# A change to a kernel

A Trainium2 kernel in Tile. Each change is traced through the code before it is run; then its result is given, and at the end why.

## The inputs

From the reference program:

~~~python
D_MODEL = 1024
BATCH = 1
SEQ = 512
DEPTH = 2
DEC_BATCH = 8
DEC_SEQ = 4
PAST_LEN = 2048
PAGE_SIZE = 128
N_META = 16
N_A_LAYERS = DEPTH // 2
N_B_LAYERS = DEPTH - N_A_LAYERS
RW_HEAD = 64
RW_HEADS = D_MODEL // RW_HEAD
RW_DECAY_LORA = 64
RW_A_LORA = 64
RW_GATE_LORA = 128
GN_EPS = 64e-5
MLA_HEADS = D_MODEL // 128
QK_NOPE = 128
QK_ROPE = 64
V_HEAD = 128
KV_RANK = D_MODEL // 4
Q_RANK = 3 * D_MODEL // 8
ROPE_BASE = 10000.0
Q_BLOCK = 128
ATTN_SCALE = (QK_NOPE + QK_ROPE) ** -0.5
D_FF = 4 * D_MODEL
NORM_EPS = 1e-6
kernel_name = 'rwkv7_mla_yoco_decode_step'
~~~

The reference program's inputs, by name, type and shape:

~~~text
x_prompt: float32 [1, 512, 1024]
x_sample: float32 [8, 4, 1024]
state_wkv: float32 [1, 8, 16, 64, 64]
state_shift: float32 [1, 8, 1024]
cache_latent: float32 [160, 128, 256]
cache_krope: float32 [160, 128, 64]
page_table: int32 [8, 16]
meta_tokens: float32 [16, 1024]
rw_mu: float32 [1, 6, 1024]
rw_wr: float32 [1, 1024, 1024]
rw_wk: float32 [1, 1024, 1024]
rw_wv: float32 [1, 1024, 1024]
rw_wo: float32 [1, 1024, 1024]
rw_w0: float32 [1, 1024]
rw_w1: float32 [1, 1024, 64]
rw_w2: float32 [1, 64, 1024]
rw_a0: float32 [1, 1024]
rw_a1: float32 [1, 1024, 64]
rw_a2: float32 [1, 64, 1024]
rw_g1: float32 [1, 1024, 128]
rw_g2: float32 [1, 128, 1024]
rw_kk: float32 [1, 1024]
rw_ka: float32 [1, 1024]
rw_rk: float32 [1, 16, 64]
rw_lnx_g: float32 [1, 1024]
rw_lnx_b: float32 [1, 1024]
norm_mix: float32 [2, 1024]
norm_ffn: float32 [2, 1024]
ffn_up: float32 [2, 1024, 4096]
ffn_down: float32 [2, 4096, 1024]
kv_norm: float32 [1024]
w_dkv: float32 [1024, 256]
lat_norm: float32 [256]
w_kr: float32 [1024, 64]
w_uk: float32 [256, 8, 128]
w_uv: float32 [256, 8, 128]
w_dq: float32 [1, 1024, 384]
q_norm: float32 [1, 384]
w_uq: float32 [1, 384, 8, 192]
w_o_mla: float32 [1, 1024, 1024]
norm_final: float32 [1024]
~~~

## The kernel

This version passes the check below. Parts that the changes do not touch are left out, as marked.

~~~python
import math
from contextlib import ExitStack, contextmanager
import numpy as np
import concourse.bass as bass
import concourse.tile as tile
from concourse import mybir
F32 = mybir.dt.float32
F32R = mybir.dt.float32r
I32 = mybir.dt.int32
BF16 = mybir.dt.bfloat16
AF = mybir.ActivationFunctionType
ALU = mybir.AluOpType
AX = mybir.AxisListType
PSUM = bass.MemoryType.PSUM
DRAM = bass.MemoryType.DRAM
D = 1024
KT = 8
NMETA = 16
SEQ = 512
TP = SEQ + NMETA
DB = 8
DT = 4
TS = DB * DT
T = TP + TS
TH = T // 2
TA = 256
TPAD = 576
NCH = 9
C = 64
H = 16
NP = 8
NPAGE = 16
PAGE = 128
PAST = NPAGE * PAGE
NH = 8
RANK = 256
QR = 384
ROPE = 64
N1 = TP - NMETA + TS
N1H = N1 // 2
ATTN_SCALE = 192 ** -0.5
DECAY_C = math.exp(-0.5)
NORM_EPS = 1e-6
GN_EPS = 64e-5
VECS = ["mu0", "mu1", "mu2", "mu3", "mu4", "mu5", "w0", "a0", "kk", "ka", "rk", "lng", "lnb",
        "mix0", "mix1", "ffn0", "ffn1", "kvn", "fin"]
VI = {n: i for i, n in enumerate(VECS)}
def _fm(v):
    return np.ascontiguousarray(v.reshape(-1, 128).T)
def _wchunks(w, width=128):
    k, m = w.shape
    return w.reshape(k // 128, 128, m // width, width).transpose(2, 1, 0, 3).reshape(m // width, 128, -1)
def _consts():
# ... lines 54 to 66 left out
    same = (seq[:, None] == seq[None, :]) & (s[:, None] < 48) & (s[None, :] < 48)
# ... lines 68 to 70 left out
    c["seqm"] = np.concatenate([sm, sm], 0).astype(np.float32)
    d0 = np.ones((TPAD,), np.float32)
    d0[np.arange(0, 512, 64)] = 0
    d0[512] = 0
    d0[np.arange(528, 560, 4)] = 0
    d0[560:] = 0
    c["d0"] = np.broadcast_to(d0, (128, TPAD))
    return c
def _consts_mla():
# ... lines 80 to 82 left out
    pos = np.concatenate([np.arange(TP), np.tile(PAST + np.arange(DT), DB)]).astype(np.float32)
    ang = (pos[:, None] * inv[None, :]).astype(np.float32).astype(np.float64)
    c["cos"] = np.tile(np.cos(ang).T.astype(np.float32), (4, 1))
    c["sin"] = np.tile(np.sin(ang).T.astype(np.float32), (4, 1))
# ... lines 87 to 93 left out
def _masks_mla():
    q = np.arange(128)
    causal = np.where(q[None, :] <= q[:, None], 0.0, -1e30)
    own = np.zeros((2, 128, 32))
    for g in range(2):
        for r in range(128):
            b, t = 4 * g + r // 32, r % 4
            for k in range(32):
                own[g, r, k] = 0.0 if (k // 4 == b and k % 4 <= t) else -1e30
    m = np.concatenate([np.eye(128), causal, own[0], own[1]], 1)
    return m.astype(mybir.dt.np(BF16))
CONSTS = _consts()
COFF = {}
# ... lines 107 to 110 left out
CW = _o
def lay_out(a):
# ... lines 113 to 144 left out
    ch += f1
    r["wall"] = np.ascontiguousarray(np.concatenate(ch, 0))
    lora = np.concatenate([a["rw_w1"][0], a["rw_a1"][0], a["rw_g1"][0]], 1)
    r["lora1"] = np.ascontiguousarray(lora.reshape(2, 4, 128, 256).transpose(0, 2, 1, 3)).reshape(2, 128, 1024)
    r["lora2"] = np.ascontiguousarray(_wchunks(np.concatenate([a["rw_w2"][0], a["rw_a2"][0]], 0)))
    r["lorag"] = np.ascontiguousarray(_wchunks(a["rw_g2"][0]))
    st = a["state_wkv"][0].reshape(DB, NP, 2, 64, 64)
    r["state"] = np.ascontiguousarray(st.transpose(2, 4, 1, 0, 3)).reshape(128, NP, DB, 64)
    r["qng"] = _fm(a["q_norm"][0])
    r["latg"] = _fm(a["lat_norm"])
# ... lines 155 to 165 left out
    r["pt"] = np.ascontiguousarray(pt.reshape(1, -1))
    r["ptr"] = np.ascontiguousarray(np.repeat(pt.reshape(DB * NPAGE // 2, 2), 64, axis=1).T)
    r["g128"] = np.arange(128).astype(np.int32).reshape(128, 1)
    r["g64"] = (np.arange(128) % 64).astype(np.int32).reshape(128, 1)
    return r
OUT_SHAPES = {
    "o_shift": (128, KT, 9),
    "o_wkvp": (128, NP, 64),
    "o_wkvs": (128, NP, DB, 64),
    "o_lat": (128, 2, T),
    "o_kr": (64, T),
    "o_y": (128, KT, N1),
}
class Kern:
    NA, NB, NS, NM, NC = 21, 10, 9, 36, 22
    EARLY = 2
    wide = TPAD
    ORDER = ["B0 P R C0 P D-1 A1 P E0 P"] * NP
    def __init__(self, tc, I, O):
        self.tc, self.nc, self.I, self.O = tc, tc.nc, I, O
        self.es = ExitStack()
        P = lambda **k: self.es.enter_context(tc.tile_pool(**k))
        self.cp = P(name="cp", bufs=1)
        self.wp = P(name="wp", bufs=2)
        self.ps = P(name="ps", bufs=2, space=PSUM)
        self.dr = P(name="dr", bufs=1, space=DRAM)
        self.xp = P(name="xp", bufs=1)
        self.wq, self.wi, self.pumps = [], 0, []
        r8 = lambda i: list(range(i, i + 8))
        up, dn = [r8(32), r8(40), r8(56), r8(72)], [r8(48), r8(64), r8(80), r8(88)]
# ... lines 196 to 199 left out
        rk, nxt = [8], dict(R=9)
        for p in range(NP):
            for o in self.ORDER[p].split():
                if o in nxt and nxt[o] < 16:
                    rk.append(nxt[o])
                    nxt[o] += 1
                elif o == "B0":
                    rk.append(16 + p)
        self.wseq = r8(0) + rk + list(range(24, 28)) + wo1 + early + wo1 + early + late
        self.wseq += range(96, I["wall"].shape[0])
        self.nw = len(self.wseq)
        self.npage = I["latT"].shape[0]
    def a(self, name, shape=None, dt=F32):
        return self.ap_.tile(shape or [128, self.wide], dt, tag="a", name=name)
    def b(self, name, shape):
        return self.bq_.tile(shape, F32, tag="b", name=name, bufs=self.nb)
    def s(self, name):
        return self.ap_.tile([128, 2, 64], F32, tag="s", name=name, bufs=self.NS)
    def ring(self, tag, name, shape, bufs, pool=None):
        return (pool or self.rp).tile(shape, F32, tag=tag, name=name, bufs=bufs)
    def f2(self, name, shape, dt=F32R):
        t = self.bq_.tile([shape[0], 2] + shape[1:], dt, tag="b", name=name, bufs=self.nb)
        return t[:, 0], t[:, 1]
    def q(self, st, name, shape):
        return self.a(name, shape) if st else self.ring("r", name, shape, NP)
    def xr(self, name, shape):
        return self.ring("x", name, shape, 2 * KT)
    def pt(self, p, name, shape=None):
        return self.a(name, shape)
    def keep(self, name, shape=None):
        return self.xp.tile(shape or [128, T], F32, tag="keep", name=name, bufs=KT)
    def c(self, name, shape=None, dt=F32):
        if self.cp_ is None:
            return self.a(name, shape, dt)
        return self.cp_.tile(shape or [128, self.wide], dt, tag="c", name=name)
    def pool(self, name, bufs=1, side=None):
        e = ExitStack()
        return e.enter_context(self.tc.tile_pool(name=name, bufs=bufs, side=side, reuse_waits="tile")), e
    def mm(self, n=TH):
        t = self.ps.tile([128, 1024], F32, tag="mm", name="mm", bufs=2)
        return t.rearrange("p (h n) -> p h n", n=512)[:, :, :n]
    def sm(self):
        return self.ps.tile([128, 512], F32, tag="sm", name="sm", bufs=4)
    def prefetch(self, keep=None):
        if self.wi >= self.nw:
            return
        nc, i = self.nc, self.wi
        self.wi += 1
        raw = self.wp.tile([128, 1024], F32, tag="raw", name=f"raw{i}", bufs=2)
        nc.sync.dma_start(raw, self.I["wall"][self.wseq[i]])
        tile = keep or (lambda n: self.wp.tile([128, 1024], F32R, tag=n, name=f"{n}{i}"))
        hi, lo = tile("whi"), tile("wlo")
        nc.scalar.copy(hi, raw)
        nc.vector.tensor_sub(lo, raw, hi.bitcast(F32))
        self.wq.append((hi, lo))
    def next_w(self, width=128, used=1024):
        while not self.wq:
            self.prefetch()
        hi, lo = self.wq.pop(0)
        self.prefetch()
        return tuple(t[:, :used].rearrange("p (k m) -> p k m", m=width) for t in (hi, lo))
    def mm3(self, v, w, xs, off, n, first=True, last=True):
        nc = self.nc
        wh, wl = w
        for k, (xh, xl) in enumerate(xs):
            for e, (wt, xt) in enumerate(((wh, xh), (wh, xl), (wl, xh))):
                for h in range(2):
                    nc.tensor.matmul(v[:, h, :], wt[:, k, :], xt[:, off + h * n: off + (h + 1) * n],
                                     start=(first and k == 0 and e == 0), stop=(last and k == len(xs) - 1 and e == 2))
    def pmul(self, out, a, b):
        self.nc.gpsimd.tensor_mul(out, a, b)
    def mmk(self, v, w, xs):
        wh, wl = w
        for k, (xh, xl) in enumerate(xs):
            for e, (wt, xt) in enumerate(((wh, xh), (wh, xl), (wl, xh))):
                self.nc.tensor.matmul(v, wt[:, k, :], xt, start=(k == 0 and e == 0), stop=(k == len(xs) - 1 and e == 2))
    def mmf(self, v, lhs, rhs, n, start=True, stop=True):
        for h in range(2):
            self.nc.tensor.matmul(v[:, h, :], lhs, rhs[:, h * n:(h + 1) * n], start=start, stop=stop)
    def vec(self, name, k):
        i = VI[name] * KT + k
        return self.vecs[:, i:i + 1]
    def vecall(self, name):
        return self.vecs[:, VI[name] * KT:(VI[name] + 1) * KT]
    def low(self):
        tc = self.tc
        @contextmanager
        def lane():
            old = tc.cur_priority
            tc.cur_priority = self.lane
            yield
            self.lane = tc.cur_priority
            tc.cur_priority = old
        return lane()
    def pump(self, n):
        while n > 0 and self.pumps:
            try:
                next(self.pumps[0])
                n -= 1
            except StopIteration:
                self.pumps.pop(0)
    def split(self, hi, lo, src, gain=None):
        nc = self.nc
        if gain is None:
            nc.scalar.copy(hi, src)
            nc.vector.tensor_sub(lo, src, hi.bitcast(F32))
        else:
            nc.scalar.activation(hi, src, AF.Copy, scale=gain)
            nc.vector.scalar_tensor_tensor(lo, src, gain, hi.bitcast(F32), ALU.mult, ALU.subtract)
    def rsqrt(self, out, psv, scale, bias, power=-0.5):
        nc = self.nc
        nc.scalar.activation(out.rearrange("p (h n) -> p h n", h=2), psv, AF.Ln, scale=scale, bias=bias)
        nc.scalar.activation(out, out, AF.Exp, scale=power)
    def setup(self):
        nc, cp, I = self.nc, self.cp, self.I
        nc.scalar.preload_act_table_set("natural_log_exp_and_others")
        self.vecs = cp.tile([128, len(VECS) * KT], F32, name="vecs")
        self.cst = cp.tile([128, CW], F32, name="cst")
# ... lines 318 to 326 left out
        self.eps = cp.tile([128, 3], F32, name="eps")
# ... lines 328 to 330 left out
        self.neg = cp.tile([128, 3 * KT], F32, name="neg")
# ... lines 332 to 334 left out
    def rwkv(self):
        nc, tc, I, O, dr = self.nc, self.tc, self.I, self.O, self.dr
# ... lines 337 to 341 left out
        W_D = dr.tile([NCH, 128, H, 128], F32, name="W_D")
        R_D = dr.tile([NCH, 128, NP, 64], F32, name="R_D")
        AK_D = dr.tile([NCH, 128, H, 64], F32, name="AK_D")
        V_D = dr.tile([NCH, 128, NP, 64], F32, name="V_D")
        VF_D = dr.tile([NP, 128, T], F32, name="VF_D")
        BV_D = dr.tile([NP, 128, T], F32, name="BV_D")
        A_D = dr.tile([2, 2, 4, 8, 64, 64], F32, name="A_D")
        At_D = dr.tile([2, 8, 64, 64], F32, name="At_D")
        X_D = [dr.tile([2, 2, 4, 8, 32, 32], F32, name=f"X_D{i}") for i in range(2)]
        XT_D = [dr.tile([2, 4, 8, 32, 32], F32, name=f"XT_D{i}") for i in range(2)]
        X16_D = dr.tile([3, 2, 8, 16, 16], F32, name="X16_D")
        LE = self.cp.tile([128, NP, 17], F32, name="LE")
        self.nb = self.NB
        self.bq_, self.bqsk = self.pool("bq")
        self.rp, rsk = self.pool("rp", side="right")
        l1 = []
        rstd = self.a("rstd")
        sho = self.a("sho", [128, KT, 9])
        xn, xx = self.xin, [self.a(f"xx{k}") for k in range(KT)]
        shf = self.a("shf", [128, KT, DB])
        nc.scalar.dma_start(shf, I["shift"])
        def pair(name, k):
            return tuple(self.rp.tile([128, T], F32R, tag="x", name=f"{name}{i}{k}", bufs=2 * KT) for i in "hl")
        def mix(m, k, a=0, b=T, t=None):
            t = self.a(f"mx{m}_{k}") if t is None else t
            nc.vector.scalar_tensor_tensor(t[:, a:b], xx[k][:, a:b], self.vec(f"mu{m}", k), xn[k][:, a:b], ALU.mult, ALU.add)
            return t
        def mixs(m, k, hl, a=0, b=T):
            t = mix(m, k, a, b, None if m == 3 else self.ring("r", f"mx{m}{k}", [128, TPAD], NP))
            self.split(hl[0][:, a:b], hl[1][:, a:b], t[:, a:b])
        xv = [pair("xv", k) for k in range(KT)]
        V = [self.a(f"V{p}") for p in range(NP)]
        spans = (slice(0, TA), slice(TA, T))
        for s in spans:
            q = self.sm()
            n = s.stop - s.start
            for k in range(KT):
                sq = self.a("sq")
                if s.start:
                    nc.gpsimd.tensor_mul(sq[:, s], xn[k][:, s], xn[k][:, s])
                else:
                    nc.scalar.square(sq[:, s], xn[k][:, s])
                nc.tensor.matmul(q[:, :n], cst["ones"], sq[:, s], start=(k == 0), stop=(k == KT - 1))
            nc.scalar.activation(rstd[:, s], q[:, :n], AF.Ln, scale=1.0 / D, bias=self.eps[:, 0:1])
            nc.scalar.activation(rstd[:, s], rstd[:, s], AF.Exp, scale=-0.5)
        held = lambda n: self.bq_.tile([128, 1024], F32R, tag="b", name=n, bufs=self.nb)
        for i in range(4):
            self.prefetch(held)
        wv = [tuple(t.rearrange("p (k m) -> p k m", m=512) for t in self.wq.pop(0)) for i in range(4)]
        def values(acc, w, k, i):
            xh, xl = xv[k]
            s = spans[i]
            for p in range(4):
                for e, (wt, xt) in enumerate(((w[0], xh), (w[0], xl), (w[1], xh))):
                    nc.tensor.matmul(acc[p][i], wt[:, k % 2, 128 * p:128 * p + 128], xt[:, s], start=(k == 0 and e == 0), stop=(k == KT - 1 and e == 2))
        def accs():
            acc = []
            for p in range(2):
                t = self.ps.tile([128, 1024], F32, tag="mm", name="mm", bufs=2)
                acc.append((t[:, 0:TA], t[:, 512:512 + T - TA]))
            return acc + [(self.sm()[:, :TA], self.sm()[:, :T - TA]) for p in range(2)]
        def leave(acc, half, i):
            for p in range(4):
                (nc.scalar.copy if p % 2 else nc.vector.tensor_copy)(V[4 * half + p][:, spans[i]], acc[p][i])
        acc = accs()
        for i, s in enumerate(spans):
            a, b = s.start, s.stop
            for k in range(KT):
                xk, d = xn[k], xx[k]
                nc.vector.scalar_tensor_tensor(xk[:, s], xk[:, s], self.vec("mix0", k), rstd[:, s], ALU.mult, ALU.mult)
                eng = nc.vector if a == 0 and k < 3 else nc.gpsimd
                lo = max(a, 1)
                eng.tensor_sub(d[:, lo:b], xk[:, lo - 1:b - 1], xk[:, lo:b])
                if a == 0:
                    nc.scalar.mul(d[:, 0:1], xk[:, 0:1], -1.0)
                else:
                    nc.gpsimd.tensor_sub(d[:, TP:T:DT], shf[:, k, :], xk[:, TP:T:DT])
                    nc.scalar.copy(sho[:, k, :], xk[:, TP - 1:T:DT])
                mixs(3, k, xv[k], a, b)
                values(acc, wv[k // 2], k, i)
            leave(acc, 0, i)
        for i in range(2):
            t = self.b(f"l1_{i}", [128, 4, 256])
            nc.sync.dma_start(t.rearrange("p k n -> p (k n)"), I["lora1"][i])
            l1.append(t)
        lm = []
        acc = accs()
        self.prefetch()
        for j in range(4):
            w = self.next_w(512)
            for k in (2 * j, 2 * j + 1):
                t = self.b(f"lm{k}", [128, 2, T])
                lm.append((mix(1, k, t=self.ring("r", f"lw{k}", [128, TPAD], NP)), mix(4, k, t=t[:, 0]), mix(5, k, t=t[:, 1])))
            for k in (2 * j, 2 * j + 1):
                for i in range(2):
                    values(acc, w, k, i)
        for i in range(2):
            leave(acc, 1, i)
        nc.gpsimd.dma_start(O["o_shift"], sho)
        hw, hg = self.a("hw"), self.a("hg")
        va, vg = self.mm(), self.mm()
        for k in range(KT):
            l = l1[k // 4][:, k % 4, :]
            st = dict(start=(k == 0), stop=(k == KT - 1))
            fw, fa, fg = lm[k]
            for h in range(2):
# ... lines 448 to 451 left out
        th = nc.scalar.activation(hv(hw)[0:64], va[0:64], AF.Tanh)
        with tc.issue_after(th.ins):
            nc.scalar.preload_act_table_set("natural_log_exp_and_others")
        nc.scalar.copy(hv(hw)[64:128], va[64:128])
        nc.scalar.activation(hv(hg), vg, AF.Exp, scale=-1.0)
        nc.scalar.activation(hg[:, :T], hg[:, :T], AF.Ln, bias=1.0)
        nc.scalar.activation(hg[:, :T], hg[:, :T], AF.Exp, scale=-1.0)
        def v_out(p):
# ... lines 460 to 463 left out
            for w0, wn in ((0, 4), (4, 4), (8, 2)):
                q = self.sm()
                for w in range(wn):
                    a, b = max(w0 + w - 1, 0) * 64, min(w0 + w + 1, NCH) * 64
                    rows = slice(64, 128) if w0 + w == 0 else slice(0, b - a)
                    if w0 + w == 0:
                        nc.tensor.matmul(q[rows, 0:128], lhsT=v[:, a:b], rhs=ident, start=True, stop=True)
                    else:
                        nc.tensor.transpose(q[rows, w * 128:(w + 1) * 128], v[:, a:b], ident)
                qv = q.rearrange("p (w n) -> p w n", n=128)
                up = min(w0 + wn, NCH) - w0
                nc.vector.tensor_copy(vt[64:128, w0:w0 + up, :], qv[64:128, 0:up, 0:64])
                lo = max(w0, 1)
                nc.scalar.copy(vt[0:64, lo - 1:w0 + wn - 1, :], qv[0:64, lo - w0:wn, 64:128])
            nc.gpsimd.dma_start(V_D[:, :, p, :].rearrange("c t v -> t c v"), vt)
        xr, xk = [], []
        for k in range(KT):
            xr.append(pair("xr", k))
            mixs(0, k, xr[k])
            v_out(k)
        for k in range(KT):
            xk.append((self.xp.tile([128, T], F32R, tag="keep", name=f"xkh{k}", bufs=KT), self.a(f"xkl{k}", dt=F32R)))
            mixs(2, k, (xk[k][0], xk[k][1][:, :T]))
        def inverse(st):
            N = [self.q(st, f"N{st}{i}", [128, 16, 32]) for i in range(2)]
            X = self.b(f"X{st}", [128, 32, 32])
# ... lines 490 to 504 left out
            XT = self.b(f"XT{st}", [128, 32, 32])[0:64]
# ... lines 506 to 508 left out
        def inverse_tail():
            t = self.a("N16")
            N = t[0:48, 0:256].rearrange("p (a b) -> p a b", b=16)
            t = self.a("X16")
            X = t[0:48, 0:256].rearrange("p (a b) -> p a b", b=16)
# ... lines 514 to 531 left out
        G = [dict() for _ in range(NP)]
        rr = [None] * NP
        def sigm(rows, lw2, bias, out_bias, t):
            z = self.mm()
            for h in range(2):
                nc.tensor.matmul(z[:, h, :], lw2[rows], hw[rows, h * TH:(h + 1) * TH], start=True, stop=True)
            nc.scalar.activation(hv(t), z, AF.Exp, scale=-1.0, bias=bias)
            nc.gpsimd.memset(t[:, T:], 0.0)
            nc.scalar.activation(t[:, :T], t[:, :T], AF.Ln, bias=1.0)
            nc.scalar.activation(t[:, :T], t[:, :T], AF.Exp, scale=-1.0, bias=out_bias)
            return t
        def stage_a(p):
            g = G[p]
            lw2 = self.ring("lw", f"lw{p}", [128, 128], 2, self.ap_)
            nc.sync.dma_start(lw2, I["lora2"][p])
            lw, L = self.a("lw"), self.a("L")
# ... lines 548 to 560 left out
        def stage_r(p):
            w = self.next_w()
            v = self.mm()
            self.mm3(v, w, xr, 0, TH)
            rr[p] = r = self.ring("r", f"r{p}", [128, TPAD], NP)
            nc.gpsimd.memset(r[:, T:], 0.0)
            nc.scalar.copy(hv(r), v)
        def stage_b(p):
            g = G[p]
# ... lines 570 to 573 left out
            self.mm3(kv, w, xk, 0, TH)
            g["kkr"], g["ks"] = kkr, ks = self.ring("r", f"kkr{p}", [128, TPAD], NP), self.a("ks")
            nc.gpsimd.memset(kkr[:, T:], 0.0)
            nc.gpsimd.memset(ks[:, T:], 0.0)
            nc.scalar.activation(hv(kkr), kv, AF.Copy, scale=self.vec("kk", p))
            nc.vector.tensor_mul(hv(ks), kv, hv(g["fac"]))
            g["sq"] = sq = g["fac"]
            nc.scalar.square(sq[:, :T], kkr[:, :T])
        def headsum(src):
            z = self.mm()
            self.mmf(z, cst["bd"], src, TH)
            return z
        def stage_c1(p):
            g = G[p]
            z = headsum(g["sq"])
            nrm = self.pt(p, "nrm")
            nc.scalar.activation(hv(nrm), z, AF.Ln)
            nc.scalar.activation(nrm[:, :T], nrm[:, :T], AF.Exp, scale=-0.5)
            nc.vector.scalar_tensor_tensor(g["kkr"][:, :T], nrm[:, :T], 1e12, g["kkr"][:, :T], ALU.min, ALU.mult)
        def stage_c2(p):
# ... lines 594 to 599 left out
            il = c9(g["ilam"])
            for h2, hs in enumerate(halves):
                nc.vector.tensor_mul(AK[hs, :, h2, :], c9(av)[hs], il[hs])
                self.pmul(AK[hs, :, 1 - h2, :], c9(ks)[hs], il[hs])
# ... lines 604 to 612 left out
        def stage_d(p):
            g = G[p]
            AK, QR = g["AK"], g["QR"]
            for c0, cn in ((0, 4), (4, 4), (8, 1)):
# ... lines 617 to 619 left out
                for c in range(cn):
                    for h2, hs in enumerate(halves):
                        nc.tensor.matmul(qs[h2][:, c * 128:(c + 1) * 128], AK[hs, c0 + c].rearrange("p a n -> p (a n)"),
                                         QR[hs, c0 + c].rearrange("p a n -> p (a n)"), start=True, stop=True)
                for h2, hs in enumerate(halves):
                    nc.vector.tensor_mul(sc[:, :, h2, :], qs[h2][:, :cn * 128].rearrange("p (a n) -> p a n", n=128),
                                         m.unsqueeze(1).to_broadcast([128, cn, 128]))
                    if c0 < 8:
                        nc.sync.dma_start(A_D[p // 4, h2, p % 4, c0:c0 + cn].rearrange("c s t -> s c t"), sc[hs, :, h2, 0:64])
                    else:
                        nc.sync.dma_start(At_D[h2, p], sc[hs, 0, h2, 0:64])
                    nc.scalar.copy(sc[hs, :, h2, 0:64], QR[hs, c0:c0 + cn, 0, :])
                nc.gpsimd.dma_start(W_D[c0:c0 + cn, :, 2 * p:2 * p + 2, :].rearrange("c s h t -> s c (h t)"),
                                    sc.rearrange("p c h t -> p c (h t)"))
# ... lines 634 to 644 left out
        TT = [None, None]
# ... lines 646 to 688 left out
        def pk(q, n):
            return q[:, 0:64 * n].rearrange("p (a n) -> p a n", n=64)
# ... lines 691 to 709 left out
        def together(*gens):
            gens = list(gens)
            while gens:
                for t in list(gens):
                    for _ in range(t[1]):
                        try:
                            next(t[0])
                        except StopIteration:
                            gens.remove(t)
                            break
# ... lines 720 to 736 left out
        def chunk(st, c, hf):
            d = ch[st][c]
            W, V, AK, R = (d[k] for k in ("W", "V", "AK", "R"))
# ... lines 740 to 744 left out
            SL = self.s("SL")
# ... lines 746 to 789 left out
        SQ = self.xp.tile([128, NP, 2, TS], F32, name="SQ")
        def stage_s(p):
            s0, QR = G[p]["s0"], G[p]["QR"]
            q = self.sm()
            qv = q[:, 0:2 * TS].rearrange("p (m t) -> p m t", t=TS)
            for b in range(DB):
                bs = slice(DT * b, DT * b + DT)
                for hs in halves:
                    nc.tensor.matmul(qv[hs, :, bs], s0[hs, b, :], QR[hs, 8, :, NMETA + DT * b:NMETA + DT * b + DT], start=True, stop=True)
            nc.scalar.copy(SQ[:, p], qv)
        def tail(st):
# ... lines 801 to 803 left out
            QR = self.a("QRt", [128, 4, 2, NMETA])
            RS = self.a("RS", [128, 4, 48])
# ... lines 806 to 868 left out
        NPUMP = [0, 0, 0, 0, 4, 4, 4, 4]
# ... lines 870 to 950 left out
        self.rs = self.xp.tile([128, T], F32, name="rs")
# ... lines 952 to 974 left out
        FA, FB, FC = 0, 1, 1
        def run(*gens):
            for g in gens:
                yield from g
        SEG = ((0, TA), (TA, T))
# ... lines 980 to 989 left out
        live = run(inv, merge(1))
# ... lines 991 to 1007 left out
        def last():
            yield from tail(1)
            together((out(4, TA, T), 1), (out(6, TA, T), 1), (fa, 1))
            yield
            yield from states(1)
# ... lines 1013 to 1016 left out
    def begin(self, off, names):
        self.pst = dict(off=off, names=names, acc=None, out={n: [] for n in names})
# ... lines 1019 to 1035 left out
    def stat(self, power):
        s = self.pst
        n = (T - s["off"]) // 2
        v = self.mm(n)
        self.mmf(v, self.k["ones"], s["acc"], n)
        r = self.a("rstd")
        self.rsqrt(r[:, :2 * n], v, 1.0 / D, self.eps[:, 0:1], power)
        return r
    def stat_seg(self, a, b):
        n = b - a
        nc, v = self.nc, self.mm(n)
        nc.tensor.matmul(v[:, 0, :], self.k["ones"], self.acc[:, a:b], start=True, stop=True)
        nc.scalar.activation(self.rs[:, a:b], v[:, 0, :], AF.Ln, scale=1.0 / D, bias=self.eps[:, 0:1])
        nc.scalar.activation(self.rs[:, a:b], self.rs[:, a:b], AF.Exp, scale=-1.0)
# ... lines 1050 to 1079 left out
    def ffn(self, l, off, nxt):
# ... lines 1081 to 1084 left out
        SEG = ((0, TA), (TA, T)) if l == 0 else ((off, off + n), (off + n, T))
# ... lines 1086 to 1117 left out
        def down(hid, last):
            for m in range(KT):
                w = self.next_w()
                v = self.mm(n)
                self.mm3(v, w, hid, 0, n)
                t = self.c("fd")
                nc.vector.tensor_mul(hv(t), v, hv(rs[0]))
                nc.vector.tensor_add(x[m][:, off:T], x[m][:, off:T], t[:, :n2])
                if last:
                    self.post(m)
# ... lines 1128 to 1140 left out
    def mla(self):
        nc, tc, I, O, x = self.nc, self.tc, self.I, self.O, self.x
        ident = self.k["ident"]
        mp = self.mp
        mk = mp.tile([128, 320], BF16, name="mk")
        nc.sync.dma_start(mk, I["maskm"])
        idb, causal = mk[:, 0:128], mk[:, 128:256]
        sml = mp.tile([128, 8], F32, name="sml")
# ... lines 1149 to 1151 left out
        ptt = mp.tile([1, DB * NPAGE], I32, name="ptt")
        nc.sync.dma_start(ptt, I["pt"])
        idx = mp.tile([128, DB * NPAGE // 2 + 1], I32, name="idx")
# ... lines 1155 to 1159 left out
        pidx = mp.tile([128, DB * NPAGE + 1], I32, name="pidx")
# ... lines 1161 to 1168 left out
        rot = mp.tile([128, 128], F32, name="rot")
        nc.sync.dma_start(rot, I["constm"][:, 2 * T:])
        def hv(t, n, off=0):
            return t[:, off:off + 2 * n].rearrange("p (h n) -> p h n", n=n)
        def rope(dst, src, off, n):
            v = self.mm(n)
            self.mmf(v, rot, src, n)
            t = self.c("rt")
            nc.vector.tensor_mul(hv(t, n), v, hv(sin, n, off))
            nc.vector.tensor_mul(dst[:, :2 * n], src[:, :2 * n], cos[:, off:off + 2 * n])
            nc.vector.tensor_add(dst[:, :2 * n], dst[:, :2 * n], t[:, :2 * n])
        def rms(tiles, n, count):
            acc = self.c("rac")
            for i, t in enumerate(tiles):
                if i == 0:
                    nc.scalar.square(acc[:, :2 * n], t[:, :2 * n])
# ... lines 1185 to 1190 left out
            r = self.a("rms")
            self.rsqrt(r[:, :2 * n], v, 1.0 / count, self.eps[:, 0:1])
            return r
        xq, xk = self.pst["out"]["mix1"], self.pst["out"]["kvn"]
# ... lines 1195 to 1205 left out
        for m in range(2):
# ... lines 1207 to 1212 left out
            if m == 0:
                rq = rms(cq, N1H, QR)
                cs = []
                for i in range(3):
                    hi, lo = self.a(f"cqh{i}", dt=F32R), self.a(f"cql{i}", dt=F32R)
                    self.split(hi[:, :N1], lo[:, :N1], cq[i][:, :N1], qng[:, i:i + 1])
                    cs.append((hi, lo))
        w = self.next_w()
        v = self.mm()
# ... lines 1222 to 1225 left out
        def latents():
            rl = rms(lat, TH, RANK)
            for m in range(2):
                nc.vector.scalar_tensor_tensor(lat[m][:, :T], lat[m][:, :T], latg[:, m:m + 1], rl[:, :T], ALU.mult, ALU.mult)
                nc.gpsimd.dma_start(O["o_lat"][:, m, :], lat[m][:, :T])
                hi, lo = self.a(f"lath{m}", dt=F32R), self.a(f"latl{m}", dt=F32R)
                self.split(hi[:, :TP], lo[:, :TP], lat[m][:, :TP])
                ls.append((hi, lo))
        qn, qr, later = [], [], []
        for s in range(2):
            for j in range(3):
                w = self.next_w(256, 768)
                for i in range(2):
                    v = self.mm(N1H)
                    self.mm3(v, tuple(t[:, :, 128 * i:128 * i + 128] for t in w), cs, 0, N1H)
                    t = self.a("q") if j < 2 else self.c("qrr")
                    for f in later:
# ... lines 1243 to 1251 left out
                    if s == j == i == 0:
                        latents()
                    if s == j == 0 and i == 1:
                        rope(kr, krr, 0, TH)
                        nc.gpsimd.dma_start(O["o_kr"], kr[0:64, :T])
        for f in later:
            f()
        def page(name):
            return mp.tile([128, 2, 320], F32, tag="page", name=name, bufs=16)
        def half_k(t):
            return t.rearrange("p a b -> p (a b)")[:, 0:512]
        qlT = mp.tile([128, 2, DB, 32], F32, name="qlT")
        q = self.sm()
        qv = q.rearrange("p (r b h t) -> p r b h t", r=2, b=DB, h=NH)
        for j in range(4):
            wk = half_k(page(f"wukT{j}")).rearrange("p (a b) -> p a b", a=2)
            nc.sync.dma_start(wk, I["wukT"][:, 2 * j:2 * j + 2])
            for i in range(2):
                h = 2 * j + i
                for r in range(2):
                    nc.tensor.matmul(qv[:, r, :, h, :], wk[:, i, 128 * r:128 * r + 128], qn[h][:, SEQ:N1].rearrange("p (b t) -> p b t", t=DT),
                                     start=True, stop=True)
        nc.vector.tensor_copy(qlT.rearrange("p r b n -> p (r b n)"), q)
        qrs = mp.tile([128, 2, DB, 32], F32, name="qrs")
# ... lines 1276 to 1280 left out
        latS = mp.tile([32, RANK], F32, name="latS")
# ... lines 1282 to 1285 left out
        olT = mp.tile([128, 2, 2, 128], F32, name="olT")
        KB = [(0, 16)] + [(16 + 128 * i, 128) for i in range(4)]
# ... lines 1288 to 1292 left out
        Vm = [mp.tile([80, 256], F32R, name=f"Vm{i}") for i in range(2)]
        Pm = [mp.tile([80, SEQ], F32R, name=f"Pm{i}") for i in range(2)]
        for t in Vm + Pm:
            nc.scalar.copy(t, zero[0:80, :t.shape[1]])
        qs_, rs_ = [None] * NH, [None] * NH
        def keys(j):
            wh, wl = self.next_w(256)
            for i in range(2):
                h = 2 * j + i
                v = self.mm(TP // 2)
                c = slice(128 * i, 128 * i + 128)
                self.mm3(v, (wh[:, 0:2, c], wl[:, 0:2, c]), ls, 0, TP // 2)
                hi, lo = self.a("knh", dt=F32R), self.a("knl", dt=F32R)
                nc.scalar.copy(hv(hi, TP // 2), v)
                nc.vector.tensor_sub(hv(lo, TP // 2), v, hv(hi, TP // 2).bitcast(F32))
                kn.append((hi, lo))
                qs_[h] = hi, lo = self.a("qnh", [128, SEQ], F32R), self.a("qnl", [128, SEQ], F32R)
                self.split(hi, lo, qn[h][:, 0:SEQ])
                a, b = (slice(0, 64), slice(64, 128)) if i == 0 else (slice(64, 128), slice(0, 64))
                rs_[h] = r = self.a("qrs", [128, SEQ], F32R)
                self.split(r[a], r[b], qr[j][a, 0:SEQ])
                qn[h] = None
            vt = []
            for b0 in (1, 3):
                q = self.sm()
                for b in (b0, b0 + 1):
                    value_block(q[:, 256 * (b - b0):256 * (b - b0) + 256], wh, wl, b)
                t = self.a("V", [128, 512])
                nc.vector.tensor_copy(t, q)
                vt += [t[:, 0:256], t[:, 256:512]]
            q = self.sm()
            value_block(q[0:16, 0:256], wh, wl, 0)
            m = Vm[j % 2]
            nc.scalar.copy(m[0:16], q[0:16, 0:256])
            nc.vector.tensor_sub(m[64:80], q[0:16, 0:256], m[0:16].bitcast(F32))
            nc.scalar.copy(m[32:48], q[0:16, 0:256])
            V.append([m] + vt)
        def value_block(o, wh, wl, b):
            k0, kw = KB[b]
            for k in range(2):
                lh, ll = ls[k]
                for e, (w, l) in enumerate(((wh, lh), (wh, ll), (wl, lh))):
                    nc.tensor.matmul(o, l[:, k0:k0 + kw], w[:, 2 + k, :], start=(k == 0 and e == 0), stop=(k == 1 and e == 2))
        sp = mp
        def scores(h, i):
# ... lines 1338 to 1340 left out
            pt = self.ps.tile([128, 1024], F32, tag="mm", name="mm", bufs=2)
# ... lines 1342 to 1345 left out
            for x in range(nb):
                o, ks = pv[:, x, :], slice(x * w, x * w + w)
                nc.tensor.matmul(o, qh[:, qs], nh[:, ks], start=True, stop=False)
                nc.tensor.matmul(o, ql[:, qs], nh[:, ks], start=False, stop=False)
                nc.tensor.matmul(o, qh[:, qs], nl[:, ks], start=False, stop=False)
                nc.tensor.matmul(o, r[:, qs], kh[:, ks], start=False, stop=False)
                nc.tensor.matmul(o, r[b, qs], kl[b, ks], start=False, stop=x < nb - 1)
            nc.tensor.matmul(pv[:, nb - 1, w - 128:w], idb, causal, start=False, stop=True)
            Pt = self.c("P")
            pn = Pt[:, :n].rearrange("p (h n) -> p h n", n=w)
            st = sp.tile([128, 2], F32, tag="pst", name="pst", bufs=6)
# ... lines 1357 to 1361 left out
            return Pt
        def prompt_weights():
            t1, t2, t3 = self.a("PT1", [128, SEQ]), self.a("PT2", [128, SEQ]), self.a("PT3", [128, 256])
            return [None, t1, t2[:, 0:384], t3, t2[:, 384:512]]
        def weigh(h, i, PT, Pt):
            q = self.sm()
            for b in range(i + 1):
                nc.tensor.transpose(q[:, 128 * b:128 * b + 128], Pt[:, 16 + 128 * b:144 + 128 * b], ident)
            qm = q if i < 3 else self.sm()
            qm = qm[0:16, 384:512]
            nc.tensor.transpose(qm, Pt[:, 0:16], ident)
            for b in range(i + 1):
                o = 128 * (i - b)
                (nc.scalar.copy if b % 2 else nc.vector.tensor_copy)(PT[1 + b][:, o:o + 128], q[:, 128 * b:128 * b + 128])
            m, qs = Pm[h % 2], slice(128 * i, 128 * i + 128)
            nc.scalar.copy(m[0:16, qs], qm)
            nc.vector.tensor_sub(m[32:48, qs], qm, m[0:16, qs].bitcast(F32))
            nc.scalar.copy(m[64:80, qs], qm)
        def values(h, PT):
            q = self.sm()
            for b in range(5):
                q0 = 128 * (b - 1) if b > 0 else 0
                nc.tensor.matmul(q[:, q0:], V[h // 2][b][:, 128 * (h % 2):128 * (h % 2) + 128], PT[b] if b else Pm[h % 2], start=(b == 0), stop=(b == 4))
            oo[h] = oh, ol = self.a("oh", dt=F32R), self.a("ol", dt=F32R)
            self.split(oh[:, 0:SEQ], ol[:, 0:SEQ], q)
            kn[h] = qs_[h] = rs_[h] = None
        latR = I["latT"].rearrange("g p n -> (g p) n")
        order = [(b, p) for g in range(2) for p in range(0, NPAGE, 2) for b in range(4 * g, 4 * g + 4)]
        ready = []
        def page_load():
            if order:
                b, p = order.pop(0)
                t = page("lT")
                for j in range(2):
                    c = b * NPAGE + p + j
                    if j and b < 4:
                        nc.gpsimd.indirect_dma_start(out=t[:, j, :], out_offset=None, in_=latR,
                                                     in_offset=bass.IndirectOffsetOnAxis(ap=pidx[:, c:c + 1], axis=0))
                        continue
                    v = nc.sync.value_load(ptt[0:1, c:c + 1], min_val=0, max_val=self.npage - 1)
                    nc.sync.dma_start(t[:, j, :], I["latT"][bass.ds(v, 1)].rearrange("o p n -> p (o n)"))
                ready.append(t)
        def pages():
            page_load()
            return ready.pop(0)
        def sample_group(g):
            sc = []
            mx = sp.tile([128, 8], F32, tag="mx", name="mx", bufs=2)
            sm_ = sp.tile([128, 8], F32, tag="smm", name="smm", bufs=2)
            for blk in range(4):
                q = self.sm()
                for pp in range(2):
                    lt = [pages() for _ in range(4)]
                    for k in range(2):
                        cols = slice(256 * pp + 128 * k, 256 * pp + 128 * k + 128)
                        for r in range(2):
                            for bb in range(4):
                                nc.tensor.matmul(q[32 * bb:32 * bb + 32, cols], qlT[:, r, 4 * g + bb, :],
                                                 lt[bb][:, :, 128 * r + 64 * k:128 * r + 64 * k + 64], start=(r == 0), stop=False)
                        for bb in range(4):
                            nc.tensor.matmul(q[32 * bb:32 * bb + 32, cols], qrs[:, k, 4 * g + bb, :], lt[bb][:, :, 256:320], start=False, stop=True)
                    yield
                s = self.a("sc", [128, 512])
                nc.vector.reduce_max(mx[:, blk:blk + 1], q, axis=AX.X)
                nc.scalar.copy(s, q)
                sc.append(s)
            q = self.sm()
            for r in range(2):
                nc.tensor.matmul(q[:, 0:32], qlT[:, r, 4 * g:4 * g + 4, :].rearrange("p b n -> p (b n)"), lat[r][:, TP:T], start=(r == 0), stop=False)
            nc.tensor.matmul(q[:, 0:32], qrs[0:64, 0, 4 * g:4 * g + 4].rearrange("p a n -> p (a n)"), kr[0:64, TP:T], start=False, stop=False)
            nc.tensor.matmul(q[:, 0:32], idb, mk[:, 256 + 32 * g:288 + 32 * g], start=False, stop=True)
            new = sp.tile([128, 32], F32, tag="new", name="new", bufs=2)
            nc.vector.reduce_max(mx[:, 4:5], q[:, 0:32], axis=AX.X)
# ... lines 1435 to 1442 left out
            PT = []
            for i in range(4):
# ... lines 1445 to 1447 left out
                t = self.a("PTs", [128, 512])
                nc.scalar.copy(t, q)
                PT.append(t)
            q = self.sm()
            nc.tensor.transpose(q[0:32, 0:128], new, ident)
            ptn = sp.tile([32, 128], F32, tag="ptn", name="ptn", bufs=2)
            nc.vector.tensor_copy(ptn, q[0:32, 0:128])
            qa = self.sm()
            for jp in range(8):
# ... lines 1457 to 1463 left out
                for k in range(2):
                    for bb in range(4):
                        rs = slice(32 * bb, 32 * bb + 32)
                        o = 256 * (jp % 2) + 128 * k + 32 * bb
                        nc.tensor.matmul(qa[rs, 0:RANK], PT[jp // 2][:, o:o + 32], nat[bb][:, RANK * k:RANK * k + RANK], start=(jp == 0 and k == 0), stop=False)
                yield
            for bb in range(4):
                rs = slice(32 * bb, 32 * bb + 32)
                nc.tensor.matmul(qa[rs, 0:RANK], ptn[:, rs], latS, start=False, stop=True)
            os_ = sp.tile([128, RANK], F32, tag="os", name="os", bufs=2)
            nc.scalar.activation(os_, qa[:, 0:RANK], AF.Copy, scale=sm_[:, 5:6])
# ... lines 1475 to 1479 left out
        def heads():
            late, done = [], []
            for h in range(NH):
                PT = prompt_weights()
                for i in range(4):
                    if h % 2 and i == 2 and h < NH - 1:
                        keys(h // 2 + 1)
                    late.append((h, i, PT, scores(h, i)))
                    if done:
                        values(*done.pop(0))
                    if len(late) > AHEAD:
                        x = late.pop(0)
                        weigh(*x)
                        if x[1] == 3:
                            done.append((x[0], x[2]))
                    yield
            for x in late:
                weigh(*x)
            values(NH - 1, PT)
            yield
        AHEAD = 2
        wuv = []
        with tc.manual_schedule(engines={mybir.EngineType.SP}):
            for _ in range(3):
                page_load()
            keys(0)
            b = heads()
            s = [sample_group(0), sample_group(1)]
            for i, g in enumerate([0] * 6 + [0, 0, 1] * 6 + [1] * 12):
                next(s[g], None)
                next(b, None)
                if i == 27:
                    for j in range(4):
                        wuv.append(half_k(page(f"wuvf{j}")))
                        nc.sync.dma_start(wuv[j], I["wuvf"][:, 2 * j:2 * j + 2].rearrange("p i r n -> p (i r n)"))
            for _ in b:
                pass
        q = self.sm()
        for j in range(4):
            wv = wuv[j].rearrange("p (i r n) -> p i r n", i=2, r=2)
            for i in range(2):
                h = 2 * j + i
                for r in range(2):
                    nc.tensor.matmul(q[:, 32 * h:32 * h + 32], wv[:, i, r, :],
                                     olT[:, r].rearrange("p g (b h t) -> p (g b) h t", h=NH, t=DT)[:, :, h, :], start=(r == 0), stop=(r == 1))
        for h in range(NH):
            oh, ol = oo[h]
            self.split(oh[:, SEQ:N1], ol[:, SEQ:N1], q[:, 32 * h:32 * h + 32])
        self.begin(NMETA, ["ffn1"])
        for m in range(KT):
            w = self.next_w()
            v = self.mm(N1H)
            if m == 0:
                for h in range(2):
                    self.mmk(v[:, h, :], w, [(t[:, h * N1H:(h + 1) * N1H], u[:, h * N1H:(h + 1) * N1H]) for t, u in oo])
            else:
                self.mm3(v, w, oo, 0, N1H)
            nc.vector.tensor_add(hv(x[m], N1H, NMETA), v, hv(x[m], N1H, NMETA))
            self.post(m)
    def final(self):
        nc, x = self.nc, self.x
        rstd = self.stat(-0.5)
        for k in range(KT):
            y = self.c("y")
            nc.vector.scalar_tensor_tensor(y[:, :N1], x[k][:, NMETA:T], self.vec("fin", k), rstd[:, :N1], ALU.mult, ALU.mult)
            nc.sync.dma_start(self.O["o_y"][:, k, :], y[:, :N1])
    def run(self):
        self.ap_, self.ask = self.pool("ap", self.NA)
        self.setup()
        self.rwkv()
        self.cp_, e = self.pool("cf", self.NC, "right")
        self.ffn(0, 0, (0, ["mix1", "kvn"]))
        e.close()
        self.mp, e = self.pool("mp", 1, "right")
        self.cp_, e2 = self.pool("cm", 7, "right")
        self.mla()
        e2.close()
        e.close()
        self.cp_, e = self.pool("cl", 24, "right")
        self.ffn(1, NMETA, (NMETA, []))
        self.final()
        e.close()
        self.ask.close()
        self.es.close()
def collect(r):
    y = r["o_y"].transpose(1, 0, 2).reshape(D, N1).T
    sh = r["o_shift"].transpose(1, 0, 2).reshape(D, 9).T
    lat = r["o_lat"].transpose(1, 0, 2).reshape(RANK, T).T
    kr = r["o_kr"].T
    c = np.ascontiguousarray
    return (c(y[:SEQ])[None], c(y[SEQ:]).reshape(DB, DT, D),
            c(r["o_wkvp"].reshape(2, 64, NP, 64).transpose(2, 0, 3, 1)).reshape(1, 1, H, 64, 64), c(sh[0])[None, None],
            c(lat[:TP])[None], c(kr[:TP])[None],
            c(r["o_wkvs"].reshape(2, 64, NP, DB, 64).transpose(3, 2, 0, 4, 1)).reshape(1, DB, H, 64, 64), c(sh[1:])[None],
            c(lat[TP:]).reshape(DB, DT, RANK), c(kr[TP:]).reshape(DB, DT, ROPE))
def kernel(**inputs):
    import concourse.bacc as bacc
    from concourse.bass_utils import run_bass_kernel_spmd
    arrays = lay_out({k: np.asarray(v) for k, v in inputs.items()})
    nc = bacc.Bacc("TRN2", target_bir_lowering=False, num_devices=1)
    I = {n: nc.dram_tensor(n, a.shape, mybir.dt.from_np(a.dtype), kind="ExternalInput").ap() for n, a in arrays.items()}
    O = {n: nc.dram_tensor(n, s, F32, kind="ExternalOutput").ap() for n, s in OUT_SHAPES.items()}
    with tile.TileContext(nc) as tc:
        Kern(tc, I, O).run()
    r = run_bass_kernel_spmd(nc, [arrays], core_ids=[0])
    return collect(r.results[0])
~~~

## The check

Each version is built for the chip and then run in the instruction-level simulator with its race detector on. The run must end, and the outputs must be finite and agree with the reference within bounds. A version can fail by a data race, a semaphore race, a deadlock, NaN or inf, wrong values, a read of memory that it has not written, or a refusal by the build. The simulator fills memory that was never written with NaN and refuses most reads of bytes that still belong to an earlier tile. Tile gives a tile its slot at its first write; tiles of one tag take their slots in the order in which the code first writes them, while other ready work may be reordered; a deadlock over slots is found when the kernel is built.

## Change 1, to the kernel above

~~~diff
--- before.py
+++ after.py
@@ -1,5 +1,5 @@
 import math
-from contextlib import ExitStack, contextmanager
+from contextlib import ExitStack, contextmanager, nullcontext
 import numpy as np
 import concourse.bass as bass
 import concourse.tile as tile
@@ -376,7 +376,7 @@
             q = self.sm()
             n = s.stop - s.start
             for k in range(KT):
-                sq = self.a("sq")
+                sq = self.ring("r", "sq", [128, TPAD], NP)
                 if s.start:
                     nc.gpsimd.tensor_mul(sq[:, s], xn[k][:, s], xn[k][:, s])
                 else:
@@ -385,9 +385,24 @@
             nc.scalar.activation(rstd[:, s], q[:, :n], AF.Ln, scale=1.0 / D, bias=self.eps[:, 0:1])
             nc.scalar.activation(rstd[:, s], rstd[:, s], AF.Exp, scale=-0.5)
         held = lambda n: self.bq_.tile([128, 1024], F32R, tag="b", name=n, bufs=self.nb)
-        for i in range(4):
-            self.prefetch(held)
-        wv = [tuple(t.rearrange("p (k m) -> p k m", m=512) for t in self.wq.pop(0)) for i in range(4)]
+        MS = {mybir.EngineType.DVE}
+        WL = [1, 2, 4, 6]
+        raws, wv = [], []
+        def wload(*ii):
+            for i in ii:
+                raw = self.wp.tile([128, 1024], F32, tag="raw", name=f"raw{i}", bufs=2)
+                nc.sync.dma_start(raw, self.I["wall"][self.wseq[i]])
+                raws.append(raw)
+                hi, lo = held("whi"), held("wlo")
+                nc.scalar.copy(hi, raw)
+                wv.append((hi, lo))
+            self.wi += len(ii)
+        def wlo_(i):
+            hi, lo = wv[i]
+            nc.vector.tensor_sub(lo, raws[i], hi.bitcast(F32))
+            if i < 2:
+                wload(i + 2)
+            wv[i] = tuple(t.rearrange("p (k m) -> p k m", m=512) for t in wv[i])
         def values(acc, w, k, i):
             xh, xl = xv[k]
             s = spans[i]
@@ -406,7 +421,7 @@
         acc = accs()
         for i, s in enumerate(spans):
             a, b = s.start, s.stop
-            for k in range(KT):
+            def s1(k):
                 xk, d = xn[k], xx[k]
                 nc.vector.scalar_tensor_tensor(xk[:, s], xk[:, s], self.vec("mix0", k), rstd[:, s], ALU.mult, ALU.mult)
                 eng = nc.vector if a == 0 and k < 3 else nc.gpsimd
@@ -417,7 +432,26 @@
                 else:
                     nc.gpsimd.tensor_sub(d[:, TP:T:DT], shf[:, k, :], xk[:, TP:T:DT])
                     nc.scalar.copy(sho[:, k, :], xk[:, TP - 1:T:DT])
-                mixs(3, k, xv[k], a, b)
+            def s2(k):
+                t = mix(3, k, a, b)
+                nc.scalar.copy(xv[k][0][:, s], t[:, s])
+                return t
+            def s3(k, t):
+                nc.vector.tensor_sub(xv[k][1][:, s], t[:, s], xv[k][0][:, s].bitcast(F32))
+            with (tc.manual_schedule(engines=MS) if a == 0 else nullcontext()):
+                if a == 0:
+                    wload(0, 1)
+                t = [None] * KT
+                for k in range(KT + 2):
+                    if k < KT:
+                        s1(k)
+                    if a == 0 and k in WL:
+                        wlo_(WL.index(k))
+                    if 1 <= k <= KT:
+                        t[k - 1] = s2(k - 1)
+                    if k >= 2:
+                        s3(k - 2, t[k - 2])
+            for k in range(KT):
                 values(acc, wv[k // 2], k, i)
             leave(acc, 0, i)
         for i in range(2):
@@ -1386,7 +1420,12 @@
             self.split(oh[:, 0:SEQ], ol[:, 0:SEQ], q)
             kn[h] = qs_[h] = rs_[h] = None
         latR = I["latT"].rearrange("g p n -> (g p) n")
-        order = [(b, p) for g in range(2) for p in range(0, NPAGE, 2) for b in range(4 * g, 4 * g + 4)]
+        turns = [0] * 10 + [0, 0, 1] * 4 + [1] * 14
+        order = []
+        for i, g in enumerate(turns):
+            p = 2 * turns[:i].count(g)
+            if p < NPAGE:
+                order += [(b, p) for b in range(4 * g, 4 * g + 4)]
         ready = []
         def page_load():
             if order:
@@ -1394,7 +1433,7 @@
                 t = page("lT")
                 for j in range(2):
                     c = b * NPAGE + p + j
-                    if j and b < 4:
+                    if j and b < 6:
                         nc.gpsimd.indirect_dma_start(out=t[:, j, :], out_offset=None, in_=latR,
                                                      in_offset=bass.IndirectOffsetOnAxis(ap=pidx[:, c:c + 1], axis=0))
                         continue
@@ -1505,9 +1544,10 @@
             keys(0)
             b = heads()
             s = [sample_group(0), sample_group(1)]
-            for i, g in enumerate([0] * 6 + [0, 0, 1] * 6 + [1] * 12):
+            for i, g in enumerate(turns):
                 next(s[g], None)
-                next(b, None)
+                if i > 3:
+                    next(b, None)
                 if i == 27:
                     for j in range(4):
                         wuv.append(half_k(page(f"wuvf{j}")))
@@ -1579,7 +1619,7 @@
     nc = bacc.Bacc("TRN2", target_bir_lowering=False, num_devices=1)
     I = {n: nc.dram_tensor(n, a.shape, mybir.dt.from_np(a.dtype), kind="ExternalInput").ap() for n, a in arrays.items()}
     O = {n: nc.dram_tensor(n, s, F32, kind="ExternalOutput").ap() for n, s in OUT_SHAPES.items()}
-    with tile.TileContext(nc) as tc:
+    with tile.TileContext(nc, schedule_with_timeline_sim=True) as tc:
         Kern(tc, I, O).run()
     r = run_bass_kernel_spmd(nc, [arrays], core_ids=[0])
     return collect(r.results[0])
~~~

### Trace

1. The diff, in order. The import gains `nullcontext`. `sq` moves from tag `a` to tag `r` (8 slots). The four `prefetch(held)` calls become `wload`/`wlo_`, touching tags `raw` (2) and `b` (10), `wv` and `self.wi`. The span loop splits into `s1`, `s2`, `s3`, with VectorE in `manual_schedule` for span 0, and `values` moves to its own k loop. In `mla`, `turns` replaces both the page order and the step list, the GpSimd condition becomes `b < 6`, and heads start at `i > 3`. `TileContext` gains `schedule_with_timeline_sim=True`.

2. `sq`. `ring("r", "sq", [128, TPAD], NP)` matches `ring(tag, name, shape, bufs)`, and later users such as `lw{k}` have the same shape and the same 8 slots. Sixteen tiles are written, each read by one matmul on the same columns `s`. Tile number 8 waits for the matmul of tile 0, which needs nothing later. GpSimd and ScalarE write SBUF only. The ring does not grow.

3. Weight order. `wload(0, 1)` takes raw0, raw1, copies hi0, hi1, and sets `wi` to 2. At k=1, `WL.index(1)` is 0: `wlo_(0)` writes lo0 from raws[0], then `wload(2)` reuses raw0's slot and `wi` is 3. At k=2, `wlo_(1)` gives lo1 and `wload(3)`, `wi` 4. At k=4 and k=6 come lo2 and lo3, with no load since `i < 2` is false. Is any `wv` entry read unreshaped? Each is replaced by its `m=512` view inside its own `wlo_`, and `values` runs after all four. The later `prefetch()` starts at 4, as before, provided `wi` was 0 on entry (lines 337 to 341 are left out, but the old code popped its four tuples from an empty queue on the same assumption).

4. Do the lists `raws` and `t` keep slots occupied? `xv` fills all 16 slots of tag `x` and stays referenced by `values`, while `xr` takes 16 more under that tag and the kernel passes. A Python reference therefore does not hold a slot; the last access frees it. Raw2 waits for hi0 and lo0, both already earlier in the code, and lo0 is in VectorE's fixed order.

5. Tag `b`: eight weight tiles plus two `l1_` make 10 of 10. `lm0` waits for weights whose last reads are the `values` calls of span 1, earlier in code. That closes.

6. The software pipeline. k=0: s1(0). k=1: s1(1), lo0, s2(0). k=2: s1(2), lo1, s2(1), s3(0). Middle, k=5: s1(5), s2(4), s3(3). k=8: s2(7), s3(6). k=9: s3(7). All eight hi and lo pieces exist. VectorE's fixed order never puts a read before its producer: s2(k) needs `d`, written in s1(k) by VectorE or GpSimd, column 0 by ScalarE; s3(k) needs ScalarE's hi copy, whose input is s2(k). ScalarE and GpSimd wait on earlier VectorE work only.

7. Tag `a` in this part. Two `mx3` tiles overlap: t[k-1] is written before s3(k-2). Others are rstd, shf, sho, eight `xx`, and V0 to V3 after span 0: 15 at span 1, 17 with the two, of 21. No cycle over slots shows.

8. Span edges. In span 1, `xk[:, lo-1:b-1]` starts at column 255, which span 0 normalised. `values` writes `acc[p][i]` with start at k=0 and stop at k=7, e=2, each acc in its own bank. The closures use `s`, `a`, `b` within the same trip. The moved `values` changes only timing.

9. `turns` has 10 + 12 + 14 = 36 entries: 18 zeros, 18 ones, equal to the old 18 and 18. Group 0 takes turns 0 to 7 with p = 0 to 14. Group 1 takes turns 12, 15, 18, 21, 22, 23, 24, 25 with p = 0 to 14. Each resumption takes four pages b = 4g..4g+3, which is how `order` lists them. 64 entries, 64 `pages()` calls. Order correct.

10. Page slots. Three prefetched pages wait through turns 8 to 11 while the second half of group 0 runs; that leaves 13 of 16. Lines 1457 to 1463, which fill `nat`, are left out. At i=27 `order` is empty, so the four `wuvf` pages leave 12.

11. `b < 6` reads `pidx[:, c:c+1]` up to c = 95. The tile has `DB * NPAGE + 1` = 129 columns, so the access is in bounds. Who fills columns 64 to 95? Lines 1161 to 1168 are left out; the verdict cannot rest on them. An indirect DMA is legal from GpSimd by the Trainium skill's DMA page, and Tile makes the waits.

12. Heads. They get 32 turns of their 33 yields; `for _ in b` drains the rest before `oo` is read.

13. PSUM. Could `sm` with 4 slots jam? Group 0's `qa` spans turns 9 to 20, group 1's `q` spans 12 to 15 and 18 to 21, and `weigh` at i=3 needs two more: four, the same overlap that the old list had. The two `qa` tiles never overlap, as group 1 reaches its own at turn 27. That fits.

14. Tag `a` in `mla`. `keys(1)`, `keys(2)`, `keys(3)` move from turns 6, 14, 22 to 10, 18, 26. At turn 26 group 1 has four `sc` live where the old turn 22 had two `sc`, so about two more tiles at that peak. The printed pool size cannot be matched to this part: by plain count the old peak already exceeds 21, and what resizes it is unseen. This stays an open risk of a slot deadlock, not shown.

15. `schedule_with_timeline_sim=True` alters the scheduler's timing; dependences still come from tile accesses. Nothing printed refuses it.

16. Weighing. No printed line gives a fault. The riskiest new access is the reuse of raw0's slot by `wload(2)`, closed by `wlo_(0)` issuing its `tensor_sub` first and by Tile's release of the tile after that read. Remaining doubts are the slots at turn 26 (deadlock) and the contents of `pidx`. The forecast is a pass.

Verdict before the run: it passes the check (chance of passing: 75 in 100).

### Result

The version passed the check.

## Why change 1 passed

A near version deadlocked:

~~~text
DeadlockException: Deadlock detected!
Tile raw2_238 (needed by I-239, InstDMACopy from kernel.py::394) is waiting for a slot of tag 'raw' of pool 'wp' (bufs=2); all of that tag's slots are held by raw0_228, raw1_233.
Tile lw2_1668 (needed by I-1669, InstDMACopy from kernel.py::578) is waiting for a slot of tag 'lw' of pool 'ap' (bufs=2); all of that tag's slots are held by lw0_1193, lw1_1409.
If the tiles on a line above must be live at the same time, raise bufs= for their tag or give some of them another tag.
  line 1620, in kernel: with tile.TileContext(nc, schedule_with_timeline_sim=True) as tc:
~~~

From that version to this one:

~~~diff
--- before.py
+++ after.py
@@ -389,6 +389,6 @@
         WL = [1, 2, 4, 6]
         raws, wv = [], []
-        def wload():
-            for i in range(4):
+        def wload(*ii):
+            for i in ii:
                 raw = self.wp.tile([128, 1024], F32, tag="raw", name=f"raw{i}", bufs=2)
                 nc.sync.dma_start(raw, self.I["wall"][self.wseq[i]])
@@ -397,8 +397,10 @@
                 nc.scalar.copy(hi, raw)
                 wv.append((hi, lo))
-            self.wi += 4
+            self.wi += len(ii)
         def wlo_(i):
             hi, lo = wv[i]
             nc.vector.tensor_sub(lo, raws[i], hi.bitcast(F32))
+            if i < 2:
+                wload(i + 2)
             wv[i] = tuple(t.rearrange("p (k m) -> p k m", m=512) for t in wv[i])
         def values(acc, w, k, i):
@@ -439,5 +441,5 @@
             with (tc.manual_schedule(engines=MS) if a == 0 else nullcontext()):
                 if a == 0:
-                    wload()
+                    wload(0, 1)
                 t = [None] * KT
                 for k in range(KT + 2):
~~~

The easiest place to break was tag `raw`, which has two slots for four weight chunks. A slot is freed only after both readers of its tile have run: `nc.scalar.copy(hi, raw)` and, in `wlo_`, `nc.vector.tensor_sub(lo, raws[i], hi.bitcast(F32))`.

The near version's `wload()` wrote all four raw and hi tiles before any lo. Its message says raw2 waits while raw0 and raw1 hold both slots. The likely other half of the cycle is tag `b`. There the code first writes hi0, hi1, hi2, hi3, lo0. The deciding rule, from the stated conditions of the check, is that tiles of one tag are first written in code order. So lo0 waits for hi2, hi2 for raw2, raw2 for raw0's slot, and that slot for lo0. The message does not name tag `b`. Its `lw2` line is likely a consequence.

Here `wload(0, 1)` and `if i < 2: wload(i + 2)` give hi0, hi1, lo0, hi2, lo1, hi3, lo2, lo3. Each raw tile's lo reader comes before the load that reuses its slot, in both tags. The old kernel had the same safety through `prefetch`, which writes raw, hi and lo together.

On a chip. No chip run of this version is shown, and a pass in the simulator leaves that open.

The trace in hindsight. Step 4 decided it, with step 3's replay: raw2 waits for "hi0 and lo0, both already earlier in the code". No step checked the first-write order inside tag `b`, the likely second half of the near version's cycle; step 5 only counted its slots and followed the wait of `lm0`.

Step 13 is false in "12 to 15 and 18 to 21": `nc.scalar.copy(s, q)` follows the `yield`, so the first q lives from turn 12 to 18 and the next from 18 to 22. The peak of four `sm` tiles stands.

Step 14 guessed that something unseen resizes the pool. Steps 3, 10 and 11 touched left-out lines and said so. The pass settles, for the build and simulator, the slot doubt at turn 26 and the filling of `pidx` columns 64 to 95.

To carry over. When a fused load, copy and subtract is split across a software pipeline, list the first writes of every tag involved in code order, and check that the last reader of each slot to be reused is not itself queued, through its output's tag, behind the tile that needs that slot.
